# A change to a kernel

A Trainium2 kernel in raw Bass. Each change is traced through the code before it is run; then its result is given, and at the end why.

## The inputs

From the reference program:

~~~python
D_MODEL = 1024
BATCH = 1
SEQ = 512
DEPTH = 1
DEC_BATCH = 8
DEC_SEQ = 1
PAST_LEN = 4096
PAGE_SIZE = 128
MIX_WIDTH = D_MODEL
GM_WIDTH = MIX_WIDTH // 2
CV_WIDTH = MIX_WIDTH - GM_WIDTH
GM_HEADS = 4
GM_HEAD_DIM = GM_WIDTH // GM_HEADS
CHUNK = 128
CV_GROUPS = 4
CONV_WIDTH = 31
IN_COLS = 2 * GM_WIDTH + 2 * CV_WIDTH
N_MEM = 256
XA_HEADS = 4
XA_HEAD_DIM = D_MODEL // XA_HEADS
N_GROUPS = 4
EXPERTS_PER_GROUP = 8
TOP_K_IN_GROUP = 2
EXPERT_FF = D_MODEL // 4
EPS = 1e-6
kernel_name = "hymba_gmlp_conformer_memxattn_hmoe_step"
~~~

The reference program's inputs, by name, type and shape:

~~~text
x_prompt: float32 [1, 512, 1024]
x_sample: float32 [8, 1, 1024]
mem_prompt: float32 [1, 256, 1024]
cache_conv: float32 [1, 8, 30, 512]
cache_mem_k: float32 [1, 8, 256, 4, 256]
cache_mem_v: float32 [1, 8, 256, 4, 256]
norm_mix_g: float32 [1, 1024]
w_in: float32 [1, 1024, 2048]
gm_ln_g: float32 [1, 4, 128]
gm_ln_b: float32 [1, 4, 128]
gm_ws: float32 [1, 4, 128, 128]
gm_bs: float32 [1, 4, 128]
conv_w: float32 [1, 31, 512]
conv_b: float32 [1, 512]
cv_ln_g: float32 [1, 512]
cv_ln_b: float32 [1, 512]
w_out: float32 [1, 1024, 1024]
norm_mem_g: float32 [1, 1024]
norm_xa_g: float32 [1, 1024]
xa_wq: float32 [1, 1024, 1024]
xa_wk: float32 [1, 1024, 1024]
xa_wv: float32 [1, 1024, 1024]
xa_wo: float32 [1, 1024, 1024]
norm_ffn_g: float32 [1, 1024]
router_g: float32 [1, 1024, 4]
router_g_b: float32 [1, 4]
router_e: float32 [1, 1024, 4, 8]
router_e_b: float32 [1, 4, 8]
exp_w1: float32 [1, 4, 8, 1024, 256]
exp_w3: float32 [1, 4, 8, 1024, 256]
exp_w2: float32 [1, 4, 8, 256, 1024]
final_norm_g: float32 [1024]
~~~

## The kernel

This version passes the check below. Parts that the changes do not touch are left out, as marked.

~~~python
from contextlib import ExitStack
import numpy as np
import concourse.bass as bass
from concourse import mybir
F32 = mybir.dt.float32
F32R = mybir.dt.float32r
I32 = mybir.dt.int32
ALU = mybir.AluOpType
ACT = mybir.ActivationFunctionType
AX_X = mybir.AxisListType.X
P = 128
D = 1024
KT_D = D // P
SEQ = 512
NS = 8
T = SEQ + NS
HT = T // 2
TILES = [(0, P), (P, P), (2 * P, P), (3 * P, P), (SEQ, NS)]
NT = len(TILES)
GM = 512
HEADS = 4
TAPS = 31
# ... lines 23 to 27 left out
NG, NE = 4, 8
EXPERTS = NG * NE
# ... lines 30 to 34 left out
BAND = 32
# ... lines 36 to 39 left out
for kind in "PPPPSPPPSQSPQS":
    p = ROUNDS[-1][-1] + 1 if ROUNDS else 0
    ROUNDS.append(tuple(range(p, p + {"S": 1, "P": 2, "Q": 4}[kind])))
# ... lines 43 to 45 left out
OVER = 2 * T // CAP
# ... lines 47 to 58 left out
CAPS = [P // len(r) for r in ALL_ROUNDS for _ in r]
# ... lines 60 to 66 left out
def runs_of(values):
    out, at = [], 0
    while at < len(values):
        n, step = 1, values[at + 1] - values[at] if at + 1 < len(values) else 0
        while at + n < len(values) and values[at + n] == values[at + n - 1] + step:
            n += 1
        out.append((at, n, values[at], step))
        at += n
# ... lines 75 to 80 stand in the diff
          + [("wq", 0), ("kc", 0), ("wq", 1), ("kc", 1), ("wq", 2), ("wq", 3), ("wo", 0), ("kc", 2), ("wo", 1), ("kc", 3),
             ("kc", 4), ("vc", 3), ("kc", 5), ("kc", 6), ("vc", 0), ("vc", 1), ("vc", 2), ("kc", 7), ("vc", 4), ("vc", 5),
             ("vc", 6), ("vc", 7), ("wo", 2), ("wo", 3)])
SLOTS = 8
HOMES = {("wq", 0): 0, ("wq", 1): 1, ("wq", 2): 0, ("wq", 3): 1, ("wo", 0): 0, ("wo", 1): 1, ("wo", 2): 4, ("wo", 3): 5}
HOMES.update({("kc", i): 3 - i % 2 for i in range(8)})
# ... lines 87 to 90 left out
WEIGHTS = [key for key in STREAM if key[0][0] == "w"]
W_AT = {key: n for n, key in enumerate(WEIGHTS)}
WO_UNITS = [(k, 0) for k in range(4)] + [(k, 1) for k in range(4)] + [(k, b) for k in range(4, 8) for b in range(2)]
MM_ORDER = ([("w_in", i) for i in range(16)] + [("conv", 0), ("conv", 1)] + [("wk", i) for i in range(8)] + [("wv", i) for i in range(8)]
            + [("w_out", i) for i in range(8)]
            + [("wq", 0), ("wq", 1), ("wq", 2), ("score", 0), ("wq", 3), ("wq", 4), ("score", 1), ("wq", 5), ("wq", 6), ("score", 2),
               ("wq", 7), ("score", 3)]
            + [("pv", i) for i in range(4)] + [("wo",) + u for u in WO_UNITS])
MM_AT = {key: m for m, key in enumerate(MM_ORDER)}
TV_ORDER = ([f"x{j}" for j in range(NT - 1)] + ["cols_a", "cols_b", f"x{NT - 1}"] + ["rs0", "rs1", "ws", "cc0", "cc1"]
            + [f"v{j}" for j in range(NT)] + [f"mem{i}" for i in range(4)] + ["cs", "vs"] + [f"mix{h}" for h in range(4)]
            + ["lm0", "lm1", "kt0", "lv0", "lv1", "kt1", "kt2", "kt3"] + ["rs2", "rs3"]
# ... lines 103 to 109 stand in the diff
N_ROWS_A = 44
N_ROWS_B = TAPS * 4
def mm_after(n):
    kind, i = WEIGHTS[n]
    return MM_AT[("wo", 2 * i + 1, 1) if kind == "wo" else (kind, 2 * i + 1)] + 1
def trunk_kernel(nc, a, outs):
# ... lines 116 to 121 stand in the diff
            return ctx.enter_context(nc.semaphore(name))
        base = (nc.sbuf_base + 63) // 64 * 64
        top = [base]
        def room(nbytes):
            at = top[0]
            top[0] += (nbytes + 31) // 32 * 32
            assert top[0] <= base + 212600, top[0]
            return at
        def at(name, shape, dt, offset):
            return nc.alloc_sbuf_tensor_at(name, shape, dt, offset=offset)
        def sb(name, shape, dt=F32):
            return at(name, shape, dt, room(4 * int(np.prod(shape[1:]))))
        raw_at = [room(SLOT_BYTES) for _ in range(RAW)]
        extra_at = room(SLOT_BYTES)
        raw = [at(f"raw{i}", [P, CHUNK], F32, o) for i, o in enumerate(raw_at)]
        hl_at = [room(2 * SLOT_BYTES) for _ in range(2)]
        w_h = [at(f"w_h{i}", [P, CHUNK], F32R, o) for i, o in enumerate(hl_at)]
        w_l = [at(f"w_l{i}", [P, CHUNK], F32R, o + SLOT_BYTES) for i, o in enumerate(hl_at)]
        ROW = 4 * T
        xh_at, xl_at, x_at, ch_at, cl_at = (room(8 * ROW) for _ in range(5))
        xT = at("xT", [P, 8, T], F32, x_at)
        xH = at("xH", [P, 8, T], F32R, xh_at)
        xL = at("xL", [P, 8, T], F32R, xl_at)
        cH = at("cH", [P, 8, T], F32R, ch_at)
        cL = at("cL", [P, 8, T], F32R, cl_at)
        glu_at = room(4 * 4 * (PAST + SEQ + NS))
        glu = at("glu", [P, 4, PAST + T], F32, glu_at)
# ... lines 149 to 155 left out
        ident = sb("ident", [P, P])
# ... lines 157 to 166 left out
        rstd = at("rstd", [P, 2, HT], F32, rstd_at)
        sumsq = at("sumsq", [P, T], F32, sumsq_at)
        zt = [at(f"zt{i}", [P, T], F32, z_at + i * ROW) for i in range(2)]
        s_at = room(2048 + 4 * 4 * NS * TAPS)
        v_s = at("v_s", [P, GM], F32, s_at)
        conv_s = at("conv_s", [P, 4, NS, TAPS], F32, s_at + 2048)
# ... lines 173 to 192 left out
        more = sb("more", [P, 1], I32)
# ... lines 194 to 199 left out
        cHf = at("cHf", [P, 8, T], F32, ch_at)
        cLf = at("cLf", [P, 8, T], F32, cl_at)
        dw = [at(f"dw{i}", [P, 2, PE_TAPS, BAND], F32, o) for i, o in enumerate((extra_at, v_at))]
        conv_sq = at("conv_sq", [P, 4, T], F32, ch_at + 4 * ROW)
# ... lines 204 to 214 left out
        probs = [at(f"probs{i}", [P, 4, MEM], F32, glu_at + 4096 * i) for i in range(2)]
        qb = [at(f"qb{i}", [P, NS, XH_DIM], F32, o) for i, o in enumerate((extra_at, g1_at))]
        raw += [at(f"raw{RAW + i}", [P, CHUNK], F32, o) for i, o in enumerate((ch_at, ch_at + SLOT_BYTES, kT_at, extra_at))]
        pT = at("pT", [P, HEADS, 2, SEQ], F32, cl_at)
        q_s = at("q_s", [NS, D], F32, z_at)
        o_s = [at(f"o_s{g}", [P, D], F32, cl_at + 4096 * g) for g in range(2)]
# ... lines 221 to 227 stand in the diff
        fin_g = at("fin_g", [P, D], F32, xh_at + 4 * NT * D)
        r_at = [glu_at]
        def route(name, shape, dt=F32):
            o = r_at[0]
            r_at[0] += (4 * int(np.prod(shape[1:])) + 31) // 32 * 32
            assert r_at[0] <= rstd_at
            return at(name, shape, dt, o)
        r_bias = route("r_bias", [P, NG + EXPERTS])
        logits = route("logits", [P, NT, NG + EXPERTS])
# ... lines 237 to 239 left out
        g_ex = route("g_ex", [P, NT, NG])
        g_sum = route("g_sum", [P, NT])
        g_sel = route("g_sel", [P, NT, NG])
        e_all = route("e_all", [P, NT, NG, NE])
# ... lines 244 to 249 left out
        both = route("both", [P, NT, EXPERTS])
# ... lines 251 to 281 left out
        through = route("through", [P, EXPERTS])
        ends = at("ends", [P, OVER, EXPERTS], F32, s_at + 3840)
# ... lines 284 to 297 left out
        hot_col = at("hot_col", [P, 2, NT, LIST], F32, s_at)
        hot_no = at("hot_no", [P, 2, NT, LIST], F32, s_at + 1280)
        hot_rs = at("hot_rs", [P, 2, NT, LIST], F32, s_at + 2560)
# ... lines 301 to 305 left out
        silu = at("silu", [P, FF], F32, s_at)
        gated = at("gated", [P, FF], F32, s_at + 1024)
        aT = at("aT", [P, 2, P], F32, s_at + 2048)
# ... lines 309 to 324 left out
        mm_used = sem("mm_used")
# ... lines 326 to 328 left out
        ta_used = sem("ta_used")
# ... lines 330 to 340 left out
        diag_ready = sem("diag_ready")
        rs_ready = sem("rs_ready")
        z_act = sem("z_act")
        glu_ready = sem("glu_ready")
        dw_ready = sem("dw_ready")
        part_done = sem("part_done")
# ... lines 347 to 352 stand in the diff
        v_norm = sem("v_norm")
        v_ready = sem("v_ready")
        v_scaled = sem("v_scaled")
        a_ready = sem("a_ready")
        ttr_done = sem("ttr_done")
        mem_sq = sem("mem_sq")
# ... lines 359 to 399 left out
        w13_in = [[sem(f"w13_in{i}_{h}") for i in range(RING)] for h in range(2)]
# ... lines 401 to 440 left out
        SOURCE = {"w_in": w2d["w_in"], "wk": w2d["xa_wk"], "wv": w2d["xa_wv"], "w_out": w2d["w_out"],
                  "wq": w2d["xa_wq"], "wo": w2d["xa_wo"]}
# ... lines 443 to 449 left out
        def _(sp):
            def load(c):
                kind, i = STREAM[c]
                slot = raw[HOME[c]]
                if BEFORE[c] is None:
                    if HOME[c] in (4, 5, 6):
                        sp.wait_ge(mm_ready, MM_AT[("score", 3)] + 1)
                    if HOME[c] == 7:
                        sp.wait_ge(kc_done, 6)
                else:
                    was, wi = STREAM[BEFORE[c]]
                    if was == "x":
                        sp.wait_ge(tv_ready, TV_AT[f"x{2 * wi + 1}"] + 1)
                        sp.wait_ge(ta_ready, TA_AT[f"x{2 * wi + 1}"] + 1)
# ... lines 464 to 475 left out
                if kind == "x":
                    src = a["x_prompt"][0].rearrange("(c t p) d -> c p t d", c=2, p=P)[i]
                elif kind == "mem":
                    src = a["mem_prompt"][0].rearrange("(t p) d -> p t d", p=P)
                elif kind in ("kc", "vc"):
                    h, g = (i // 2, i % 2) if kind == "kc" else (i % 4, i // 4)
                    src = a["cache_mem_k" if kind == "kc" else "cache_mem_v"][0, 4 * g:4 * g + 4, :, h, :].rearrange(
                        "s (t p) d -> p (s t) d", p=P)
                else:
                    col = W_IN_COLS[i] if kind == "w_in" else 256 * i
                    src = SOURCE[kind][:, col:col + 256].rearrange("(k p) n -> p k n", p=P)
                w = src.shape[2]
                dst = slot[:].rearrange("p (t w) -> p t w", w=w)
                if kind == "w_out":
                    sp.dma_start(dst[:, 0:4, :], src[:, 0:4, :]).then_inc(landed[HOME[c]], 16)
                    for g in range(4):
                        rows = SOURCE[kind][GM + g * P:GM + (g + 1) * P, col:col + 256].rearrange("(r q) n -> q r n", q=BAND)
                        sp.dma_start(dst[g * BAND:(g + 1) * BAND, 4:8, :], rows).then_inc(landed[HOME[c]], 16)
                elif kind == "x":
# ... lines 495 to 498 left out
            for c in range(len(STREAM)):
# ... lines 500 to 510 left out
                if c == 16:
                    sp.wait_ge(ta_used, TA_AT["tail"] + 1)
# ... lines 513 to 518 left out
                if 17 <= c < 21:
                    h = c - 17
                    sp.wait_ge(mm_used, MM_AT[("wk", 2 * h + 1)] + 1)
                    sp.dma_start(mem_k_out[0, 0, :, h, :].rearrange("(t p) d -> p t d", p=P),
                                 zt[h % 2][:, 0:2 * XH_DIM].rearrange("p (t d) -> p t d", t=2)).then_inc(k_stored[h % 2], 16)
                if c == 24:
                    sp.wait_ge(mm_used, MM_AT[("wv", 7)] + 1)
# ... lines 526 to 548 left out
            sp.wait_ge(l_ready, W_AT[("wo", 3)] + 1)
# ... lines 550 to 552 left out
            sp.wait_ge(mm_ready, MM_AT[("wo", 5, 1)] + 1)
# ... lines 554 to 597 left out
            sp.dma_start(x2[0:NS, 4, :], x_rows[SEQ:T]).then_inc(x_back, 16)
# ... lines 599 to 601 left out
            rows = y_rows.rearrange("(t k) d -> t k d", k=2)
            for t, (t0, n) in enumerate(TILES):
                sp.dma_start(yr[t][0:n], rows[t0:t0 + n]).then_inc(yr_in[t], 16)
            for t, (t0, n) in enumerate(TILES):
                sp.wait_ge(y_out, t + 1)
                dst = y_prompt[0, t0:t0 + n, :] if t < 4 else y_sample[:, 0, :]
# ... lines 608 to 616 left out
        def _(act):
# ... lines 618 to 629 left out
            def take(name):
                assert TA_ORDER[ta_n[0]] == name
                ta_n[0] += 1
                act.wait_ge(ta_ready, ta_n[0])
                return ta[(ta_n[0] - 1) % 2]
            def split_h(n):
# ... lines 636 to 638 left out
                act.activation(w_h[n % 2][:], slot[:], ACT.Copy).then_inc(h_ready, 1)
            def square(k, n0):
                if n0 + k >= 2:
                    act.wait_ge(sq_added, n0 + k - 1)
                act.activation(zt[k % 2][:], xT[:, k, :], ACT.Square).then_inc(sq_ready, 1)
# ... lines 644 to 646 left out
            for j, (t0, n) in enumerate(TILES):
                src = take(f"x{j}")
                act.activation(xT[:, 4:8, t0:t0 + n], src.rearrange("p (k t) -> p k t", k=4)[:, :, 0:n],
                               ACT.Copy).then_inc(ta_used, 1)
# ... lines 651 to 656 left out
            act.wait_ge(ta_used, NT)
            for k in range(8):
                act.activation(xH[:, k, :], xT[:, k, :], ACT.Copy,
# ... lines 660 to 663 left out
            for n in range(8):
                if n >= 1:
                    split_h(n + 1)
                for m in (2 * n, 2 * n + 1):
                    if m in (2, 3, 6, 7):
                        g = {2: 0, 3: 1, 6: 2, 7: 3}[m]
                        act.wait_ge(mm_used, MM_AT[("w_in", m)] + 1)
                        act.activation(zt[g % 2][:], zt[g % 2][:], ACT.Sigmoid).then_inc(z_act, 1)
                    if m >= 8:
                        i = m - 8
                        act.wait_ge(mm_used, MM_AT[("w_in", m)] + 1)
                        dst = v_raw[:, i, :] if i < 4 else u_act[:, i - 4, :]
                        act.activation(dst, zt[i % 2][:], ACT.Gelu_apprx_tanh).then_inc(z_act, 1)
                    if m == 11:
                        src = take("tail")
                        act.activation(tail[:], src[0:PAST + NS, 0:GM], ACT.Copy).then_inc(ta_used, 1)
            act.wait_ge(v_mean, 1)
            act.activation(mv[:, :, :, 1], mv[:, :, :, 1], ACT.Sqrt).then_inc(v_root, 1)
            for i in range(4):
                act.wait_ge(tv_ready, TV_AT[f"mem{i}"] + 1)
                src = tv[TV_AT[f"mem{i}"] % 2].rearrange("p (k t) -> p k t", k=2)
                for kk in range(2):
                    k = 2 * i + kk
                    act.activation(xH[:, k, 0:MEM], src[:, kk, :], ACT.Copy,
# ... lines 688 to 698 left out
            for r in range(4):
                act.wait_ge(mm_ready, MM_AT[("conv", r // 2)] + 1)
                ins = act.activation(conv[:, r, 0:SEQ], mm[MM_AT[("conv", r // 2)] % 2][:, r % 2, :], ACT.Identity,
                                     bias=column("conv_b", r))
                ins.then_inc(conv_out, 1)
                if r % 2:
                    act.wait_ge(conv_out, r + 1)
                    act.sem_inc(mm_used, 1)
            act.wait_ge(m_mean, 2)
            for n in range(8, 16):
                split_h(n + 1)
                if n == 9:
                    for h in range(4):
                        act.wait_ge(a_ready, h + 1)
                        act.activation(cH[:, h, :], cLf[:, h, :], ACT.Copy).then_inc(xh_ready, 1)
# ... lines 714 to 718 left out
                if n == 11:
# ... lines 720 to 723 left out
                    for r in range(4):
                        act.wait_ge(conv_out, 4 + r + 1)
                        act.activation(cH[:, 4 + r, :], conv[:, r, :], ACT.Copy).then_inc(xh_ready, 1)
                for t in range(2):
# ... lines 728 to 730 left out
                    act.wait_ge(mm_ready, MM_AT[key] + 1)
# ... lines 732 to 738 left out
                    act.activation(dst, mm[MM_AT[key] % 2][:, 0, 0:MEM], ACT.Copy, scale=m_ss[:, t:t + 1]).then_inc(mm_used, 1)
            act.dma_start(router[:, :, 0:NG], a["router_g"][0].rearrange("(k p) g -> p k g", p=P)).then_inc(r_w_in, 16)
            act.dma_start(router[:, :, NG:], a["router_e"][0].rearrange("(k p) g e -> p k (g e)", p=P)).then_inc(r_w_in, 16)
            for n in range(16, 20):
                split_h(n + 1)
                for k in (2 * (n - 16), 2 * (n - 16) + 1):
                    act.wait_ge(mm_used, MM_AT[("w_out", k)] + 1)
                    act.activation(xH[:, k, :], xT[:, k, :], ACT.Copy,
# ... lines 747 to 753 left out
            def query_rows_out(h):
                src = take(f"qs{h}")
                act.activation(q_s[:, h * XH_DIM:(h + 1) * XH_DIM], src[0:NS, 0:XH_DIM], ACT.Copy).then_inc(ta_used, 1)
            def exps(h):
                act.wait_ge(p_max, h + 1)
                if h >= 2:
                    act.wait_ge(ta_ready, TA_AT[f"pt{h - 2}1"] + 1)
                src = mm[MM_AT[("score", h)] % 2]
# ... lines 762 to 764 left out
                last.then_inc(mm_used, 1)
            def norms(h):
                act.wait_ge(p_norm, h + 1)
                for j in range(4):
                    last = act.activation(probs[h % 2][:, j, :], probs[h % 2][:, j, :], ACT.Copy, scale=psum_p[:, h, j:j + 1])
                last.then_inc(p_ready, 1)
            def probs_turned(h):
                for t in range(2):
                    src = take(f"pt{h}{t}")
                    act.activation(pT[:, h, t, :], src, ACT.Copy).then_inc(ta_used, 1)
            def values_out(h):
                m = MM_AT[("pv", h)]
                act.wait_ge(mm_ready, m + 1)
                act.activation(xH[:, 2 * h:2 * h + 2, 0:SEQ], mm[m % 2][:], ACT.Copy).then_inc(oh_ready, 1)
# ... lines 779 to 808 left out
            act.dma_start(r_bias[:, 0:NG], a["router_g_b"][0:1, :].broadcast_to([P, NG])).then_inc(r_in, 16)
            act.dma_start(r_bias[:, NG:], a["router_e_b"][0:1].rearrange("o g e -> o (g e)").broadcast_to(
                [P, EXPERTS])).then_inc(r_in, 16)
            act.activation(xH[:, :, SEQ:T], tv[TV_AT["so"] % 2][:, 0:8 * NS].rearrange("p (k s) -> p k s", k=8),
                           ACT.Copy).then_inc(oh_ready, 1)
            for k in range(8):
                if k in (2, 4):
# ... lines 816 to 824 stand in the diff
                for b in range(2):
                    src = take(f"t{j}{b}")
                    act.activation(x2[0:n, j, 512 * b:512 * b + 512], src[0:n, :], ACT.Copy).then_inc(ta_used, 1)
                act.wait_ge(ta_used, TA_AT[f"t{j}1"] + 1)
                act.dma_start(x_rows[t0:t0 + n, :], x2[0:n, j, :]).then_inc(x_stored, 16)
            act.wait_ge(g_dif, 1)
            act.activation(g_ex[:], g_ex[:], ACT.Exp).then_inc(g_exp, 1)
            act.wait_ge(g_dif, 2)
            act.activation(w_ex[:, 0, :], w_ex[:, 0, :], ACT.Exp).then_inc(g_exp, 1)
            def columns_left(q, j, old=True):
# ... lines 835 to 837 left out
                for k in range(4):
                    last = act.activation(xeT[j][:, k, :], tv[0][:, k * P:(k + 1) * P], ACT.Copy, scale=gk[:, k:k + 1])
# ... lines 840 to 845 left out
            def y_left(q, j, scattered):
# ... lines 847 to 849 left out
                act.activation(ye[j][:, 0:512], mm[1][:, 0, :], ACT.Copy).then_inc(ya_ready, 1)
# ... lines 851 to 868 left out
            for t, (t0, n) in enumerate(TILES):
# ... lines 870 to 876 left out
        def _(dve):
# ... lines 878 to 883 left out
            def take(name):
                assert TV_ORDER[tv_n[0]] == name, (name, TV_ORDER[tv_n[0]])
                tv_n[0] += 1
                dve.wait_ge(tv_ready, tv_n[0])
                return tv[(tv_n[0] - 1) % 2]
# ... lines 889 to 894 left out
            def mm_take(key):
                m = MM_AT[key]
                dve.wait_ge(mm_ready, m + 1)
                return mm[m % 2]
            def mean(n):
                for b in range(2):
                    src = take((f"lv{b}", f"rs{2 + b}")[n])
                    dve.tensor_scalar(rstd[:, b, :], src[:, 0:HT], 1.0 / (GM, D)[n], EPS, ALU.mult, ALU.add).then_inc(tv_used, 1)
# ... lines 903 to 911 left out
            for j, (t0, n) in enumerate(TILES):
                if j == NT - 1:
                    src = take("cols_a")
                    dve.tensor_copy(cols_a[:], src[:, 0:N_ROWS_A]).then_inc(tv_used, 1)
                    src = take("cols_b")
                    dve.tensor_copy(cols_b[:].rearrange("p k i -> p (k i)"), src[:, 0:N_ROWS_B]).then_inc(tv_used, 1)
                src = take(f"x{j}")
                dve.tensor_copy(xT[:, 0:4, t0:t0 + n],
# ... lines 920 to 935 left out
            dve.wait_ge(ta_used, NT)
            def moving_l(k, n_h, row):
                dve.wait_ge(xh_ready, n_h)
                g = ROWS_A[row] + k
                dve.scalar_tensor_tensor(xL[:, k, :], xT[:, k, :], cols_a[:, g:g + 1], xH[:, k, :].bitcast(F32),
# ... lines 941 to 946 left out
            for j, (_, n) in enumerate(TILES):
                dve.tensor_scalar(diag[0:n, j, 0:n], ident[0:n, 0:n], tok_ss[0:n, j:j + 1], None, ALU.mult).then_inc(diag_ready, 1)
            for k in range(5, 8):
                moving_l(k, k + 1, "mix_g")
            for b in range(2):
                src = take(f"rs{b}")
                dve.tensor_copy(rstd[:, b, :], src[:, 0:HT]).then_inc(tv_used, 1)
            split_l(1)
            dve.wait_ge(tv_used, TV_AT["rs1"] + 1)
            def tap_weights(i):
                if i == 0:
                    dve.wait_ge(pool_made, 2)
                    link(dve.tensor_reduce(band[:], ident[:].rearrange("p (c m) -> p m c", c=4), AX_X, ALU.add))
# ... lines 960 to 962 left out
            def samples_conv(i):
                w = cols_b[:, :, i].rearrange("p (o k) -> p o k", o=1).broadcast_to([P, NS, TAPS])
                dve.wait_ge(glu_ready, i + 1)
                link(dve.tensor_copy(conv_s[:, i, :, PAST], glu[:, i, PAST + SEQ:PAST + T]))
# ... lines 967 to 970 left out
            def part_taps(count):
                for _ in range(count):
                    k, c = part_todo.pop(0)
# ... lines 974 to 983 left out
            def gate(g):
                dve.wait_ge(z_act, g + 1)
                dve.wait_ge(mm_used, MM_AT[("w_in", LINEAR[g])] + 1)
                dve.tensor_tensor(glu[:, g, PAST:PAST + T], glu[:, g, PAST:PAST + T], zt[g % 2][:],
# ... lines 988 to 990 left out
            for n in range(8):
                if n >= 1:
                    split_l(n + 1)
                for m in (2 * n, 2 * n + 1):
                    src = mm_take(("w_in", m))[:, :, 0:HT]
                    if m in LINEAR:
                        if m == 0:
                            dve.wait_ge(dve_made, 5)
                        dst = glu[:, LINEAR.index(m), PAST:PAST + T]
# ... lines 1000 to 1006 left out
                    dve.tensor_tensor(dst.rearrange("p (b t) -> p b t", b=2), src, rstd[:], ALU.mult).then_inc(mm_used, 1)
                    if m - 1 in GATES:
                        gate(GATES.index(m - 1))
                    if m == 3:
                        src = take("ws")
                        dve.wait_ge(consts_in, 16 * 4)
                        dve.tensor_copy(wsT[:].rearrange("p h i -> p (h i)"), src).then_inc(tv_used, 1)
                        for c in range(2):
                            src = take(f"cc{c}")
# ... lines 1016 to 1021 left out
                    if m >= 12:
                        for j in ((0, 1), (2, 3), (4,), ())[m - 12]:
                            t0, n_t = TILES[j]
                            src = take(f"v{j}")[0:n_t]
# ... lines 1026 to 1036 left out
            for i in range(4):
                src = take(f"mem{i}").rearrange("p (k t) -> p k t", k=2)
# ... lines 1039 to 1062 left out
            def gated_mix(h):
# ... lines 1064 to 1071 left out
                dve.tensor_tensor(u_act[:, h, SEQ:T], u_act[:, h, SEQ:T], vsT[:, h, :], ALU.mult).then_inc(a_ready, 1)
# ... lines 1073 to 1077 left out
            dve.tensor_tensor(conv[:, :, SEQ:T], src, bias, ALU.add).then_inc(tv_used, 1)
            for n in range(8, 16):
                if n != 10:
                    split_l(n + 1)
                if n == 8:
# ... lines 1083 to 1090 left out
                    for b in range(2):
                        src = take(f"lm{b}")
                        part = conv[:, :, b * HT:(b + 1) * HT]
                        dve.scalar_tensor_tensor(part, over_rows(src[:, 0:HT]), -1.0 / GM, part, ALU.mult, ALU.add).then_inc(tv_used, 1)
# ... lines 1095 to 1108 left out
            dve.wait_ge(mm_used, MM_AT[("w_out", 0)])
            for n in range(16, 20):
                split_l(n + 1)
                for k in (2 * (n - 16), 2 * (n - 16) + 1):
                    src = mm_take(("w_out", k))[:, :, 0:HT]
                    xk = xT[:, k, :].rearrange("p (b t) -> p b t", b=2)
                    dve.tensor_tensor(xk, src, xk, ALU.add).then_inc(mm_used, 1)
# ... lines 1116 to 1120 left out
            def router_scaled():
# ... lines 1122 to 1124 left out
                dve.tensor_tensor(router[:], router[:], fg, ALU.mult).then_inc(rg_ready, 1)
            def queries(k):
                src = mm_take(("wq", k))[:, :, 0:HT]
                dve.tensor_tensor(qT[:, k, :].rearrange("p (b t) -> p b t", b=2), src, rstd[:], ALU.mult).then_inc(mm_used, 1)
# ... lines 1129 to 1132 left out
            def score_sums(h):
                dve.wait_ge(mm_used, MM_AT[("score", h)] + 1)
# ... lines 1135 to 1153 left out
            def values_low(h):
                m = MM_AT[("pv", h)]
                dve.wait_ge(oh_ready, h + 1)
                dve.tensor_tensor(xL[:, 2 * h:2 * h + 2, 0:SEQ], mm[m % 2][:], xH[:, 2 * h:2 * h + 2, 0:SEQ].bitcast(F32),
                                  ALU.subtract).then_inc(mm_used, 1)
            def residual(k, b):
                src = mm_take(("wo", k, b))[:, 0, 0:HT]
                xk = xT[:, k, b * HT:(b + 1) * HT]
                dve.tensor_tensor(xk, src, xk, ALU.add).then_inc(mm_used, 1)
# ... lines 1163 to 1216 left out
            dve.tensor_tensor(xL[:, :, SEQ:T], src, xH[:, :, SEQ:T].bitcast(F32), ALU.subtract).then_inc(tv_used, 1)
# ... lines 1218 to 1234 left out
            W = NG + EXPERTS
# ... lines 1236 to 1242 left out
            dve.wait_ge(tv_used, TV_AT["lg"] + 1)
# ... lines 1244 to 1247 left out
            dve.tensor_tensor(g_ex[:], g_log, over(g_max[:], NG), ALU.subtract).then_inc(g_dif, 1)
# ... lines 1249 to 1428 left out
        def _(pe):
# ... lines 1430 to 1436 left out
            def open_ta(name):
                assert TA_ORDER[ta_n[0]] == name, (name, TA_ORDER[ta_n[0]])
                if ta_n[0] >= 2:
                    pe.wait_ge(ta_used, ta_n[0] - 1)
                ta_n[0] += 1
                return ta[(ta_n[0] - 1) % 2]
            def open_mm(key):
                m = MM_AT[key]
                if m >= 2:
                    pe.wait_ge(mm_used, m - 1)
                return mm[m % 2]
            def turn(out, src, n=P):
                return pe.transpose(out, src, ident[0:n, 0:n])
# ... lines 1450 to 1469 left out
            def sums():
                pe.wait_ge(sq_added, 8)
                for b in range(2):
                    out = open_tv(f"rs{2 + b}")
                    pe.matmul(out[:, 0:HT], ones[:], sumsq[:, b * HT:(b + 1) * HT], start=True, stop=True).then_inc(tv_ready, 1)
            pe.wait_ge(pool_made, 2)
            pe.wait_ge(dve_made, 1)
            for j, (t0, n) in enumerate(TILES):
                if j == NT - 1:
                    pe.wait_ge(params_in, 16 * 9)
                    out = open_tv("cols_a")
                    turn(out[:, 0:N_ROWS_A], rows_a[:], N_ROWS_A).then_inc(tv_ready, 1)
                    out = open_tv("cols_b")
                    turn(out[:, 0:N_ROWS_B], rows_b[:], N_ROWS_B).then_inc(tv_ready, 1)
# ... lines 1484 to 1500 left out
            def first_pair():
# ... lines 1502 to 1507 left out
                for k in range(8):
                    pe.wait_ge(xh_ready, k + 1)
                    for out, c in zip(outs, cols):
                        for b, tok in enumerate(toks):
                            pe.matmul(out[:, b, 0:HT], wh[:, k, c], xH[:, k, tok], start=k == 0, stop=False)
                pe.wait_ge(l_ready, 1)
                for out, c in zip(outs, cols):
                    for k in range(8):
                        for b, tok in enumerate(toks):
                            pe.matmul(out[:, b, 0:HT], wl[:, k, c], xH[:, k, tok], start=False, stop=False)
                token_norms()
                for out, c in zip(outs, cols):
                    for k in range(8):
                        pe.wait_ge(xl_ready, k + 1)
                        for b, tok in enumerate(toks):
                            last = pe.matmul(out[:, b, 0:HT], wh[:, k, c], xL[:, k, tok], start=False, stop=k == 7)
                    last.then_inc(mm_ready, 1)
            first_pair()
            for m in range(2, 16):
                project("w_in", m, xH, xL)
                if m == 3:
                    pe.wait_ge(masked, 1)
                    out = open_tv("ws")
                    for h in range(HEADS):
                        last = turn(out[:, h * P:(h + 1) * P], ws_rows[:, h, :])
                    last.then_inc(tv_ready, 1)
                    pe.wait_ge(rows_in, 32)
                    for c in range(2):
                        out = open_tv(f"cc{c}")
                        for i in range(4):
                            last = turn(out[:, i * 4 * PAST:(i + 1) * 4 * PAST], cache_rows[:, c, i * P:(i + 1) * P], 4 * PAST)
                        last.then_inc(tv_ready, 1)
                if m == 10:
                    pe.wait_ge(glu_ready, 4)
                    out = open_ta("tail")
                    for i in range(4):
                        last = turn(out[0:PAST + NS, i * P:(i + 1) * P], glu[:, i, SEQ:PAST + T])
                    last.then_inc(ta_ready, 1)
                if m >= 12:
                    if m == 12:
                        pe.wait_ge(z_act, 8)
                    for j in ((0, 1), (2, 3), (4,), ())[m - 12]:
                        t0, n = TILES[j]
                        out = open_tv(f"v{j}")
                        for i in range(4):
                            last = turn(out[0:n, i * P:(i + 1) * P], v_raw[:, i, t0:t0 + n])
                        last.then_inc(tv_ready, 1)
            def mem_turned(i):
                slot = raw_in(pe, ("mem", 0))
                out = open_tv(f"mem{i}")
                for kk in range(2):
                    for t in range(2):
                        c = t * D + (2 * i + kk) * P
                        last = turn(out[:, (2 * kk + t) * P:(2 * kk + t + 1) * P], slot[:, c:c + P])
                last.then_inc(tv_ready, 1)
            MEM_AT = {V_TAPS + 6: 2, V_TAPS + 8: 3}
            def conv_taps():
# ... lines 1565 to 1569 left out
                for k in range(V_TAPS, TAPS):
                    if k in MEM_AT:
                        mem_turned(MEM_AT[k])
                    if k == TAPS - 1:
                        pe.wait_ge(part_done, 4 * V_TAPS)
                        for r in range(4):
                            rows = slice(r * BAND, (r + 1) * BAND)
                            for c in range(4):
                                pe.matmul(out[r // 2][c * BAND:(c + 1) * BAND, r % 2, :], ident[rows, rows],
                                          conv[rows, c, 0:SEQ], start=False, stop=False)
                    for r in range(4):
                        rows = slice(r * BAND, (r + 1) * BAND)
                        for c in range(4):
                            last = pe.matmul(out[r // 2][c * BAND:(c + 1) * BAND, r % 2, :], dw[c // 2][rows, c % 2, k - V_TAPS, :],
                                             glu[rows, c, k:k + SEQ], start=k == V_TAPS, stop=k == TAPS - 1)
# ... lines 1585 to 1588 left out
                for r in range(4):
                    for c in range(4):
                        last = pe.matmul(o[c * BAND:(c + 1) * BAND, r * NS:(r + 1) * NS],
                                         ident[:, r * BAND:(r + 1) * BAND], cs[:, c, :],
                                         start=True, stop=True)
                last.then_inc(tv_ready, 1)
            def channel_sums(name, of):
                for b in range(2):
                    o = open_tv(f"{name}{b}")
                    for r in range(4):
                        last = pe.matmul(o[:, 0:HT], ones[:], of[:, r, b * HT:(b + 1) * HT], start=r == 0, stop=r == 3)
                    last.then_inc(tv_ready, 1)
            def keys_turned(h):
                out = open_tv(f"kt{h}")
                for kk in range(2):
                    for t in range(2):
                        c = t * XH_DIM + kk * P
                        last = turn(out[:, (2 * kk + t) * P:(2 * kk + t + 1) * P], zt[h % 2][:, c:c + P])
# ... lines 1607 to 1609 left out
            for n in range(8, 16):
# ... lines 1611 to 1620 left out
                if n == 8:
                    pe.wait_ge(v_ready, NT)
                    out = open_tv("vs")
                    for h in range(HEADS):
                        last = turn(out[:, h * NS:(h + 1) * NS], v_s[0:NS, h * P:(h + 1) * P], NS)
# ... lines 1626 to 1635 left out
                if 9 <= n < 13:
                    pe.wait_ge(mm_used, MM_AT[("wk", 2 * (n - 9) + 1)] + 1)
# ... lines 1638 to 1643 left out
            def query_rows(h):
                pe.wait_ge(mm_used, MM_AT[("wq", 2 * h + 1)] + 1)
                out = open_ta(f"qs{h}")
                for kk in range(2):
                    last = turn(out[0:NS, kk * P:(kk + 1) * P], qT[:, 2 * h + kk, SEQ:T])
# ... lines 1649 to 1657 left out
            def turned_probs(h):
                pe.wait_ge(p_ready, h + 1)
                for t in range(2):
                    out = open_ta(f"pt{h}{t}")
                    for j in range(4):
                        last = turn(out[:, j * P:(j + 1) * P], probs[h % 2][:, j, t * P:(t + 1) * P])
                    last.then_inc(ta_ready, 1)
            def values(h):
                out = open_mm(("pv", h))
                pe.wait_ge(ta_used, TA_AT[f"pt{h}1"] + 1)
# ... lines 1668 to 1687 left out
            def half_of_wo(k, b):
                n = W_AT[("wo", k // 2)]
                pe.wait_ge(l_ready, n + 1)
                out = open_mm(("wo", k, b))
                wh = w_h[n % 2][:].rearrange("p (k c) -> p k c", k=8)
                wl = w_l[n % 2][:].rearrange("p (k c) -> p k c", k=8)
                c = slice((k % 2) * P, (k % 2 + 1) * P)
                tok = slice(b * HT, (b + 1) * HT)
                for kk in range(8):
                    if (k, b) == (0, 0):
                        pe.wait_ge(mm_used, MM_AT[("pv", kk // 2)] + 1)
                    last = three(out[:, 0, 0:HT], wh[:, kk, c], wl[:, kk, c], xH[:, kk, tok], xL[:, kk, tok], kk == 0, kk == 7)
# ... lines 1700 to 1715 left out
            for t in range(2):
                last = turn(out[0:R, t * P:(t + 1) * P], s_sc[:, t, :])
# ... lines 1718 to 1721 left out
            for t in range(2):
                last = turn(out[:, t * R:(t + 1) * R], s_p[:, t * P:(t + 1) * P], R)
# ... lines 1724 to 1726 left out
            out_s = [None, None]
            for i in range(8):
                if i % 2 == 0:
                    out_s[i % 4 // 2] = open_tv(f"or{i // 4}{i % 4 // 2}")
                last = sample_values(i)
                if i % 2:
# ... lines 1733 to 1749 stand in the diff
                for k in range(8):
                    last = pe.matmul(out[:, k, 4 * g:4 * g + 4], o_s[g][:, k * P:(k + 1) * P], ident[:, 0::BAND],
                                     start=True, stop=True)
            last.then_inc(tv_ready, 1)
            pe.wait_ge(tv_used, TV_AT["so"] + 1)
            pe.wait_ge(route_made, 2)
            out = open_tv("con")
            pe.matmul(out[0:EXPERTS, 0:1], key_row[0:1, :], ones[0:1, 0:1], start=True, stop=True)
            pe.matmul(out[0:EXPERTS, 1:2], first_row[0:1, :], ones[0:1, 0:1], start=True, stop=True)
            pe.matmul(out[0:EXPERTS, 2:3], cap_row[0:1, :], ones[0:1, 0:1], start=True, stop=True).then_inc(tv_ready, 1)
            todo = []
# ... lines 1761 to 1781 stand in the diff
                    out = open_ta(f"t{j}{b}")
                    for k in range(4):
                        last = turn(out[0:n, k * P:(k + 1) * P], xT[:, 4 * b + k, t0:t0 + n])
                    last.then_inc(ta_ready, 1)
            pe.wait_ge(who_ready, 1)
            pe.wait_ge(mm_used, len(MM_ORDER))
# ... lines 1788 to 1810 left out
            def in_bands(out, hot, ready):
                for i in range(2):
                    pe.wait_ge(ready, i + 1)
                    for j, (_, n) in enumerate(TILES):
# ... lines 1815 to 1827 left out
            def gathered_columns(q, j, gathers):
                pe.wait_ge(xe_landed[j], 16 * gathers)
                rows = xe[j][:].rearrange("s (p k) -> s k p", k=KT_D)
                for k in range(KT_D):
                    last = turn(tv[k // 4][:, (k % 4) * P:(k % 4 + 1) * P], rows[:, k, :])
                last.then_inc(xt_done, 1)
            def hidden(q, j, loads, old=True):
# ... lines 1835 to 1839 left out
                for h, ready in enumerate((gate_ready, hid_ready)):
                    for s, count in loads:
                        pe.wait_ge(w13_in[h][s], count * 16)
                    for k in range(KT_D):
                        for n, (s, _) in enumerate(loads):
                            half = slice(n * cap, (n + 1) * cap)
# ... lines 1846 to 1848 left out
            def act_columns(q, old=True):
# ... lines 1850 to 1852 left out
                rows = gated[:].rearrange("s (p k) -> s k p", k=2)
                for k in range(2):
                    last = turn(ta[0][:, k * P:(k + 1) * P], rows[:, k, :])
                last.then_inc(at_done, 1)
            def down(q, loads, old=True):
# ... lines 1858 to 1864 left out
                for b in range(2):
                    c = slice(512 * b, 512 * b + 512)
                    for k in range(2):
                        for n, (s, _) in enumerate(loads):
                            half = slice(n * cap, (n + 1) * cap)
# ... lines 1870 to 1874 left out
            pe.wait_ge(ta_used, len(TA_ORDER))
# ... lines 1876 to 1895 left out
        def _(pool):
# ... lines 1897 to 1899 left out
            pool.memset(ident[:], 0.0).then_inc(pool_made, 1)
            pool.wait_ge(pool_made, 1)
            pool.affine_select(out=ident[:], in_=ident[:], compare_op=ALU.not_equal, fill=1.0, base=0,
# ... lines 1903 to 1920 left out
            for j, (_, n) in enumerate(TILES):
# ... lines 1922 to 1927 left out
            for h in range(HEADS):
                pool.wait_ge(ta_used, TA_AT[f"qs{h}"] + 1)
# ... lines 1930 to 1935 left out
            pool.wait_ge(ta_ready, TA_AT["pt31"] + 1)
# ... lines 1937 to 1961 left out
            def gather(j, index):
                pool.indirect_dma_start(out=xe[j][:], out_offset=None, in_=x_rows,
                                        in_offset=bass.IndirectOffsetOnAxis(ap=index, axis=0),
                                        bounds_check=T - 1, oob_is_err=False).then_inc(xe_landed[j], 16)
            def scatter(q, j, index):
                pool.indirect_dma_start(out=y_rows, out_offset=bass.IndirectOffsetOnAxis(ap=index, axis=0),
                                        in_=ye[j][:], in_offset=None, bounds_check=2 * T - 1,
# ... lines 1969 to 2020 left out
~~~

## The check

Each version is built for the chip and then run in the instruction-level simulator with its race detector on. The run must end, and the outputs must be finite and agree with the reference within bounds. A version can fail by a data race, a semaphore race, a deadlock, NaN or inf, wrong values, a read of memory that it has not written, or a refusal by the build. The simulator fills memory that was never written with NaN and refuses most reads of bytes that still belong to an earlier tile. The race detector takes semaphore waits and drains, with what follows from them, as order. Queue order serves between TensorE's matmuls and transposes, except in the row-tile case below; on another engine it does not order a compute instruction's write after an earlier compute instruction's read, whatever the distance. It also counts as data races, when nothing orders them, two engines on one PSUM bank and 32-partition quadrant, reads included; two matmuls from different row tiles of one tiling mode into one bank and quadrant; and two Pool instructions in which different Q7 cores both read or both write the same 16 partitions, the cores being counted from each operand's start partition. A wait on an engine's compute instruction covers its earlier compute instructions. Most reads of SBUF or PSUM bytes last written under another tensor's name are refused, padding included.

## Change 1, to the kernel above

~~~diff
--- before.py
+++ after.py
@@ -75,6 +75,8 @@
     return out
     return out
 SCALE = float(XH_DIM) ** -0.5
+LOGIT_HALVES = [(0, 2 * P), (2 * P, T - 2 * P)]
+LOGIT_BAND = P // 2
 W_IN_COLS = [1024, 1536, 1280, 1792, 512, 768, 0, 256]
 STREAM = ([("x", 0), ("x", 1)] + [("w_in", i) for i in range(8)] + [("mem", 0)]
           + [("wk", i) for i in range(4)] + [("wv", i) for i in range(4)] + [("w_out", i) for i in range(4)]
@@ -103,7 +105,7 @@
             + ["ss", "sp", "or00", "or01", "or10", "or11", "so", "con", "r2", "lg", "pos", "list", "ids", "rs_list", "rs_ids"])
 TV_AT = {key: v for v, key in enumerate(TV_ORDER)}
 TA_ORDER = ([f"x{j}" for j in range(NT)] + ["tail"]
-            + ["qs0", "qs1", "pt00", "pt01", "qs2", "pt10", "pt11", "qs3", "pt20", "pt21", "pt30", "pt31", "lg0", "lg1"]
+            + ["qs0", "qs1", "pt00", "pt01", "qs2", "pt10", "pt11", "qs3", "pt20", "pt21", "pt30", "pt31", "lg"]
             + [f"t{j}{b}" for j in range(NT) for b in range(2)])
 TA_AT = {key: a for a, key in enumerate(TA_ORDER)}
 ROWS_A = {"mix_g": 0, "mem_g": 8, "xa_g": 16, "ffn_g": 24, "conv_b": 32, "cv_g": 36, "cv_b": 40}
@@ -116,6 +118,7 @@
     (y_prompt, y_sample, conv_prompt, conv_sample, gmv_prompt, gmv_sample, mem_k_out, mem_v_out) = outs
     x_rows = nc.dram_tensor("x_rows", (T, D), F32, kind="Internal").ap()
     q_rows = nc.dram_tensor("q_rows", (HEADS, NS, XH_DIM), F32, kind="Internal").ap()
+    dbg = nc.dram_tensor("dbg", (100, 264), F32, kind="Internal").ap()
     y_rows = nc.dram_tensor("y_rows", (2 * T, D), F32, kind="Internal").ap()
     with ExitStack() as ctx:
         def sem(name):
@@ -221,7 +224,7 @@
         ttr_out = at("ttr_out", [P, MEM], F32, s_at)
         s_p = at("s_p", [NS * HEADS, MEM], F32, s_at + 1024)
         router = at("router", [P, KT_D, NG + EXPERTS], F32, s_at + 4096)
-        lg_rows = at("lg_rows", [NG + EXPERTS, T], F32, s_at)
+        lg_rows = at("lg_rows", [LOGIT_BAND + NG + EXPERTS, LOGIT_HALVES[1][1]], F32, s_at)
         mem_junk = at("mem_junk", [P, D], F32, kT_at + 4096)
         v_junk = at("v_junk", [P, D], F32, ch_at)
         x2 = at("x2", [P, NT, D], F32, xh_at)
@@ -347,6 +350,7 @@
         conv_out = sem("conv_out")
         sq_made = sem("sq_made")
         conv_norm = sem("conv_norm")
+        dsem = sem("dsem")
         convs_done = sem("convs_done")
         v_mean = sem("v_mean")
         v_root = sem("v_root")
@@ -816,9 +820,14 @@
                     split_h(25 + k // 2)
                 act.wait_ge(mm_used, MM_AT[("wo", k, 1)] + 1)
                 square(k, 8)
-            for b in range(2):
-                src = take(f"lg{b}")
-                act.activation(lg_rows[:, b * HT:(b + 1) * HT], src[0:NG + EXPERTS, 0:HT], ACT.Copy).then_inc(ta_used, 1)
+            src = take("lg")
+            for b, (_, n) in enumerate(LOGIT_HALVES):
+                rows = slice(b * LOGIT_BAND, b * LOGIT_BAND + NG + EXPERTS)
+                last = act.activation(lg_rows[rows, 0:n], src[rows, 0:n], ACT.Copy)
+            last.then_inc(ta_used, 1)
+            act.wait_ge(ta_used, TA_AT["lg"] + 1)
+            act.dma_start(dbg, lg_rows[:]).then_inc(dsem, 16)
+            act.wait_ge(dsem,16)
             act.wait_ge(tv_used, TV_AT["r2"] + 1)
             act.activation(rs5[:], rs5[:], ACT.Sqrt).then_inc(r_root, 1)
             for j, (t0, n) in enumerate(TILES):
@@ -1733,17 +1742,16 @@
                     last.then_inc(tv_ready, 1)
             W = NG + EXPERTS
             logit = []
-            def logits_of(k, b):
-                if (k, b) == (0, 0):
+            def logits_of(k):
+                if k == 0:
                     pe.wait_ge(rg_ready, 1)
-                    logit.extend((open_ta("lg0"), open_ta("lg1")))
-                pe.wait_ge(mm_used, MM_AT[("wo", k, b)] + 1)
-                last = pe.matmul(logit[b][0:W, 0:HT], router[:, k, :], xT[:, k, b * HT:(b + 1) * HT],
-                                 start=k == 0, stop=k == 7)
+                    logit.append(open_ta("lg"))
+                pe.wait_ge(mm_used, MM_AT[("wo", k, 1)] + 1)
+                for b, (t0, n) in enumerate(LOGIT_HALVES):
+                    last = pe.matmul(logit[0][b * LOGIT_BAND:b * LOGIT_BAND + W, 0:n], router[:, k, :], xT[:, k, t0:t0 + n],
+                                     start=k == 0, stop=k == 7)
                 if k == 7:
                     last.then_inc(ta_ready, 1)
-            for k in range(4):
-                logits_of(k, 0)
             pe.wait_ge(tv_used, TV_AT["or11"] + 1)
             out = open_tv("so")[:, 0:8 * NS].rearrange("p (k s) -> p k s", k=8)
             for g in range(2):
@@ -1761,21 +1769,24 @@
             for k, b in WO_UNITS[4:]:
                 half_of_wo(k, b)
                 if todo:
-                    logits_of(*todo.pop())
-                todo.append((k, b))
+                    logits_of(todo.pop())
+                if b:
+                    todo.append(k)
             out = open_tv("r2")
             pe.wait_ge(sq_added, 15)
             for j, (t0, n) in enumerate(TILES):
                 pe.matmul(out[0:n, j:j + 1], sumsq[:, t0:t0 + n], ones[:, 0:1], start=True, stop=True)
-            logits_of(*todo.pop())
+            logits_of(todo.pop())
             pe.wait_ge(sq_ready, 16)
             for j, (t0, n) in enumerate(TILES):
                 last = pe.matmul(out[0:n, NT + j:NT + j + 1], zt[1][:, t0:t0 + n], ones[:, 0:1], start=True, stop=True)
             last.then_inc(tv_ready, 1)
             out = open_tv("lg")
-            pe.wait_ge(ta_used, TA_AT["lg1"] + 1)
+            pe.wait_ge(ta_used, TA_AT["lg"] + 1)
             for j, (t0, n) in enumerate(TILES):
-                last = turn(out[0:n, j * W:(j + 1) * W], lg_rows[:, t0:t0 + n], W)
+                b = int(t0 >= LOGIT_HALVES[1][0])
+                c, rows = t0 - LOGIT_HALVES[b][0], slice(b * LOGIT_BAND, b * LOGIT_BAND + W)
+                last = pe.transpose(out[0:n, j * W:(j + 1) * W], lg_rows[rows, c:c + n], ident[rows, rows])
             last.then_inc(tv_ready, 1)
             for j, (t0, n) in enumerate(TILES):
                 for b in range(2):
~~~

### Trace

Step 1. Hunks in order.
- Constants: LOGIT_HALVES = [(0, 256), (256, 264)], since T = 520; LOGIT_BAND = 64.
- TA_ORDER: "lg0", "lg1" become one "lg"; later parities of the ta pair shift.
- `dbg`: an Internal DRAM tensor, shape (100, 264).
- `lg_rows`: from [36, 520] to [100, 264] at s_at, 1056 bytes per partition.
- `dsem`: a new semaphore.
- Activation queue: one take, two copies in partition bands 0:36 and 64:100, one ta_used increment, a self-wait, a DMA of `lg_rows[:]` to dbg, a wait on dsem.
- TensorE `logits_of(k)`: one PSUM bank with two bands; the four early calls are removed.
- TensorE loop: todo holds k only; the "lg" transposes read bands with `ident[rows, rows]`.

Step 2. The ta rotation. "x0".."x4" and "tail" take indices 0 to 5, and the twelve qs/pt names take 6 to 17. So "lg" is 18, in ta[0], and "t00" is 19, in ta[1]. `open_ta("lg")` waits ta_used >= 17; "t00" waits >= 18; "t01" (index 20, ta[0]) waits >= 19, which is the increment after the lg copies. The consumer's `take` asserts the same order. `pe.wait_ge(ta_used, len(TA_ORDER))` shrinks with the list. One ta_ready and one ta_used belong to lg, and both sides agree. Closed.

Step 3. Does the todo loop cover k = 0..7? WO_UNITS[4:] is (0,1), (1,1), (2,1), (3,1), (4,0), (4,1), ... (7,1). After (0,1) todo = [0]; (1,1) runs logits_of(0) and pushes 1; (2,1) runs 1; (3,1) runs 2; (4,0) runs 3 and pushes nothing; (4,1) finds todo empty and pushes 4; (5,0) runs 4; (5,1) pushes 5; (6,0) runs 5; (7,0) runs 6; (7,1) pushes 7. The call after r2's first matmuls runs 7. Each k once, in order, start at k = 0 and stop at k = 7. The wait `MM_AT[("wo", k, 1)] + 1` also covers (k, 0), which precedes it in MM_ORDER and is evacuated by the same queue. No cycle shows: when logits_of(k) waits for unit (k, 1), that unit has already been issued.

Step 4. Two accumulation groups in one bank. Band 0 writes partitions 0..35, quadrants 0 and 1; band 1 writes 64..99, quadrants 2 and 3. The Trainium skill's PSUM page gives the zero region of a first matmul as the bank times the quadrants written, so the second start leaves the first group's bits alone. Both contract all 128 partitions, so they are not different row tiles. Widths 256 and 264 fit in 512 fp32 columns. The starts 0 and 64 are legal column positions. `last.then_inc(ta_ready, 1)` is on the second group's final matmul, and matmuls complete in order. This closes.

Step 5. The two copies. `lg_rows[rows, 0:n]` from `src[rows, 0:n]`: b = 0 writes partitions 0..35, columns 0..255; b = 1 writes partitions 64..99, columns 0..263. Sources were written by the matmuls with exactly those extents. Written area of lg_rows: those two blocks only. Not written: partitions 36..63 entirely, and columns 256..263 of partitions 0..35.

Step 6. Who reads lg_rows next? `act.wait_ge(ta_used, TA_AT["lg"] + 1)` waits for 19, reached by the second copy, so the DMA is ordered after both. Then `act.dma_start(dbg, lg_rows[:])` takes all 100 partitions and all 264 columns. Does anything write partitions 36..63 under the name lg_rows? The only printed writer is the loop of step 5. The bytes at s_at there belong to earlier names at the same address: `v_s` [P, GM] and `ttr_out` [P, MEM], both across all 128 partitions at s_at. The check refuses most reads of bytes last written under another tensor's name, and if no one wrote them they are unwritten memory. Either way the dump reads bytes that lg_rows never received: 28 whole partitions, plus 8 columns (bytes 1024..1055) on 36 more. This holds on every schedule, as the DMA is unconditional. Shape and dtype agree with dbg, and PSUM is not involved, so the build has no printed cause to refuse it.

Step 7. dsem. The DMA adds 16 and `act.wait_ge(dsem,16)` is met by it alone. No race on the semaphore.

Step 8. The "lg" transposes. j = 0, 1 have t0 = 0, 128: b = 0, rows 0:36, c = 0, 128. j = 2, 3, 4 have t0 = 256, 384, 512: b = 1, rows 64:100, c = 0, 128, 256; the last takes n = 8, columns 256..263, which band 1 wrote. Values are right: `ident[64:100, 64:100]` is an identity on the operand's own partitions. Are they ordered in PSUM, though? A 36-row operand starting at partition 0 sits in row tile 0, one starting at 64 in row tile 64. All go to `out[0:n, ...]`, one bank, quadrants 0..3 for n = 128. Between j = 1 and j = 2 there is no wait. The skill's PSUM page says two TensorE writes from different row tiles of one tiling mode into one bank and quadrant collide, and the check counts this as a data race. j = 1 and j = 2 have the same shape, so the same mode. This is a second real fault.

Step 9. Which is met first? Both the dump and the transposes become ready on the same ta_used value, 19. A refused read stops the run where it happens; the row-tile conflict is a finding of the race detector, and the printed text does not say whether that is raised at the instruction or gathered. The transposes are short and the DMA starts later, so a detector that raises at once could speak first. The dump itself suggests that an author was inspecting values here, which fits a run that reaches the dump.

Step 10. Weighing. The rotation, todo order, zero regions and semaphores hold. Two faults remain: the dump of `lg_rows[:]` over partitions 36..63 and columns 256..263, which lg_rows never wrote; and the transposes from row tiles 0 and 64 into one bank. The forecast is a refused read at the dump, with the data race as the close alternative. The version is a real rework with a leftover dump, not a pure stub.

Verdict before the run: it reads memory that it has not written, or goes out of bounds (chance of passing: 3 in 100).

### Result

The version failed with a data race.

~~~text
PsumBankConflict: PSUM bank conflict (core 0): PE WRITE(ps2) and the earlier PE WRITE(ps2) both use PSUM bank 4, partitions 0-31, and nothing orders them: the earlier instruction is PE instruction #3045 and engine PE is only synchronized with PE instructions through #3038. PSUM collision: two Tensor Engine matmuls from different row tiles (stationary operands at SBUF partitions 0 and 64, tiling mode 64x128) write the same PSUM bank quadrant (partitions 0-127 and 0-127) without ordering. The PE array runs different row tiles of one tiling mode concurrently; on trn2 this is NRT error 1004 (PSUM_COLLISION) at 4 or more fp32 columns per matmul and silently wrong sums at 1-2 columns.
Prior Instruction I-6318 :  PE Matmult out=[dt.float32@ps2_set+36:[[1024, 128], [1, 36]]] in=[dt.float32@ident_65_set:[[128, 36], [1, 36]], dt.float32@lg_rows_134_set+128:[[264, 36], [1, 128]]] start_tensor_calc=True stop_tensor_calc=True is_transpose=True tile_size=(64, 128) tile_position=(0, 0) 
Current Instruction I-6319 :  PE Matmult out=[dt.float32@ps2_set+72:[[1024, 128], [1, 36]]] in=[dt.float32@ident_65_set+8256:[[128, 36], [1, 36]], dt.float32@lg_rows_134_set+16896:[[264, 36], [1, 128]]] start_tensor_calc=True stop_tensor_calc=True is_transpose=True tile_size=(64, 128) tile_position=(64, 0) 
~~~

## Trying a fix

Step 8 found it: I-6318 is j = 1 at row tile 0, I-6319 is j = 2 at row tile 64, mode 64x128, bank 4. A completion wait can separate them, keeping one "lg" bank. Step 6's dump reads unwritten bytes and must go too.

~~~diff
--- before.py
+++ after.py
@@ -119,5 +119,4 @@
     x_rows = nc.dram_tensor("x_rows", (T, D), F32, kind="Internal").ap()
     q_rows = nc.dram_tensor("q_rows", (HEADS, NS, XH_DIM), F32, kind="Internal").ap()
-    dbg = nc.dram_tensor("dbg", (100, 264), F32, kind="Internal").ap()
     y_rows = nc.dram_tensor("y_rows", (2 * T, D), F32, kind="Internal").ap()
     with ExitStack() as ctx:
@@ -351,5 +350,5 @@
         sq_made = sem("sq_made")
         conv_norm = sem("conv_norm")
-        dsem = sem("dsem")
+        lg_turned = sem("lg_turned")
         convs_done = sem("convs_done")
         v_mean = sem("v_mean")
@@ -827,6 +826,4 @@
             last.then_inc(ta_used, 1)
             act.wait_ge(ta_used, TA_AT["lg"] + 1)
-            act.dma_start(dbg, lg_rows[:]).then_inc(dsem, 16)
-            act.wait_ge(dsem,16)
             act.wait_ge(tv_used, TV_AT["r2"] + 1)
             act.activation(rs5[:], rs5[:], ACT.Sqrt).then_inc(r_root, 1)
@@ -1787,5 +1784,9 @@
                 b = int(t0 >= LOGIT_HALVES[1][0])
                 c, rows = t0 - LOGIT_HALVES[b][0], slice(b * LOGIT_BAND, b * LOGIT_BAND + W)
+                if j == 2:
+                    pe.wait_ge(lg_turned, 1)
                 last = pe.transpose(out[0:n, j * W:(j + 1) * W], lg_rows[rows, c:c + n], ident[rows, rows])
+                if j == 1:
+                    last.then_inc(lg_turned, 1)
             last.then_inc(tv_ready, 1)
             for j, (t0, n) in enumerate(TILES):
~~~

The transpose of j = 1 raises lg_turned on completion and j = 2 waits for it, which covers j = 0 as well; j = 2, 3 and 4 share row tile 64. The semaphore takes the place of dsem, so the count is unchanged, and the increment precedes the wait in the queue. Without the dump only written blocks of lg_rows are read. What remains is a fault in left-out lines, such as another tensor laid over s_at. Chance of passing: 88 in 100.

The patched version passed the check.

The pass confirms that the wait on lg_turned between j = 1 and j = 2 is enough order for the check; the patched version was not run on a chip. The patch cures the fault; it gives up the overlap between the two row tiles' turns, and it takes out the dump. Removing the dump was not tested alone. The wait `act.wait_ge(ta_used, TA_AT["lg"] + 1)` stays, though its DMA is gone. A second PSUM bank for band 1's turns would also separate them.

## Why change 1 failed

The deciding rule is in the check and on the PSUM page of the Trainium skill: different row tiles of one tiling mode may not write one bank and quadrant unordered, and queue order is not enough there. Before the change every turn read `lg_rows[:, t0:t0 + n]` from partition 0, so all shared one row tile. A chip would be harmed: the page records error 1004 at four or more fp32 columns per matmul, and 36 are written here.

The trace in hindsight. Step 8 found the exact pair, j = 1 and j = 2, with the right rule. Step 10 went wrong by ranking it below the dump `act.dma_start(dbg, lg_rows[:])`, after step 9 had leaned that way on a guess about what the dump was for.

Both follow the same ta_used value of 19, so neither certainty nor program order put the dump first. The last printed wait before the transposes is `pe.wait_ge(ta_used, TA_AT["lg"] + 1)`, and in this run the conflict between them was reported first. Step 9 wrote down that a detector that raises at once "could speak first", and step 10 did not use it. No run shows whether the dump would be refused; the patched version no longer has it.

Step 6 is also incomplete on ownership. On partitions 0 to 31, bytes 1024 to 1055 lie under `s_p`, placed at `s_at + 1024`, which step 6 does not name.

To carry over. When the operands of several matmuls or transposes are split over partition bands, check whether any two with no wait between them lie in different row tiles of one tiling mode and write the same PSUM bank and quadrant; TensorE queue order does not cover that case. When two faults open on one semaphore value, a fault in a compute instruction may be met before one in a DMA.
